# A change to a kernel

A Trainium2 kernel in Tile. Each change is traced through the code before it is run; then its result is given, and at the end why.

## The inputs

From the reference program:

~~~python
D_MODEL = 1024
BATCH = 1
SEQ = 256
DEPTH = 2
M_HEADS = 4
M_QK_DIM = 128
M_V_DIM = 256
M_QK_WIDTH = M_HEADS * M_QK_DIM
M_V_WIDTH = M_HEADS * M_V_DIM
M_CHUNK = 64
CONV_K = 4
A_Q_HEADS = 16
A_KV_HEADS = 4
A_HEAD_DIM = 64
A_GROUP = A_Q_HEADS // A_KV_HEADS
A_Q_WIDTH = A_Q_HEADS * A_HEAD_DIM
A_KV_WIDTH = A_KV_HEADS * A_HEAD_DIM
WINDOW = 128
N_BUCKETS = 32
MAX_DISTANCE = 128
D_FF = 4 * D_MODEL
EPS = 1e-6
IN_SIZES = (2 * M_QK_WIDTH, M_V_WIDTH, M_V_WIDTH, M_HEADS, M_HEADS,
            A_Q_WIDTH, A_KV_WIDTH, A_KV_WIDTH, D_MODEL, D_MODEL)
N_IN = sum(IN_SIZES)
kernel_name = "hybrid_mlstm_swa_sink_t5bias_sqrelu"
_drawn_inputs = setup_inputs
def setup_inputs(seed: int = 0) -> dict:
    key = jax.random.key(seed)
    ks = jax.random.split(key, 20)
    f32 = jnp.float32
    nrm = lambda k, shape, s: jax.random.normal(k, shape, f32) * s
    return {
        "x": nrm(ks[0], (BATCH, SEQ, D_MODEL), 1.0),
        "norm_mix_g": 1.0 + nrm(ks[1], (DEPTH, D_MODEL), 0.05),
        "w_in": nrm(ks[2], (DEPTH, D_MODEL, N_IN), D_MODEL ** -0.5),
        "conv_w": nrm(ks[3], (DEPTH, CONV_K, 2 * M_QK_WIDTH), CONV_K ** -0.5),
        "conv_b": nrm(ks[4], (DEPTH, 2 * M_QK_WIDTH), 0.02),
        "b_igate": nrm(ks[5], (DEPTH, M_HEADS), 0.1),
        "b_fgate": jnp.linspace(3.0, 6.0, M_HEADS, dtype=f32)[None] + nrm(ks[6], (DEPTH, M_HEADS), 0.1),
        "mlstm_norm_g": 1.0 + nrm(ks[7], (DEPTH, M_V_WIDTH), 0.05),
        "attn_sinks": nrm(ks[8], (DEPTH, A_Q_HEADS), 0.5),
        "rel_bias": nrm(ks[9], (N_BUCKETS, A_Q_HEADS), 0.5),
        "w_branch_m": nrm(ks[10], (DEPTH, M_V_WIDTH, D_MODEL), M_V_WIDTH ** -0.5),
        "w_branch_a": nrm(ks[11], (DEPTH, A_Q_WIDTH, D_MODEL), A_Q_WIDTH ** -0.5),
        "w_out": nrm(ks[12], (DEPTH, D_MODEL, D_MODEL), D_MODEL ** -0.5),
        "norm_mlp_g": 1.0 + nrm(ks[13], (DEPTH, D_MODEL), 0.05),
        "w_up": nrm(ks[14], (DEPTH, D_MODEL, D_FF), D_MODEL ** -0.5),
        "w_down": nrm(ks[15], (DEPTH, D_FF, D_MODEL), D_FF ** -0.5),
        "final_norm_g": 1.0 + nrm(ks[16], (D_MODEL,), 0.05),
    }
def setup_inputs(seed=0):
    import zlib
    import numpy as np
    out = dict(_drawn_inputs(seed))
    spreads = {}
    factors = {'conv_b': 8.0, 'b_igate': 64.0, 'mlstm_norm_g': 2.995, 'attn_sinks': 6.683}
    for name, (base, spread) in spreads.items():
        noise = np.random.default_rng([zlib.crc32(name.encode()), seed]).standard_normal(out[name].shape)
        drawn = base * np.exp(spread * noise) if base else spread * noise
        out[name] = __import__('jax').numpy.asarray(drawn.astype(out[name].dtype))
    for name, factor in factors.items():
        out[name] = (out[name] * factor).astype(out[name].dtype)
    return out
~~~

## The kernel

This version passes the check below.

~~~python
import math
from contextlib import ExitStack
import numpy as np
import concourse.bass as bass
import concourse.tile as tile
from concourse import mybir
from concourse._compat import with_exitstack
from concourse.masks import make_identity
F32 = mybir.dt.float32
F32R = mybir.dt.float32r
BF16 = mybir.dt.bfloat16
AF = mybir.ActivationFunctionType
ALU = mybir.AluOpType
P = 128
T = 256
D = 1024
KT = D // P
DEPTH = 2
EPS = 1e-6
N_IN = 6664
MV0, MO0, GATE0, AQ0, AK0, GA0, GB0 = 1024, 2048, 3072, 3080, 4104, 4616, 5640
NEG = -1.0e30
NB_BUCKETS = 32
MAXD = 128
D_FF = 4096
def t5_bucket(n):
    max_exact = NB_BUCKETS // 2
    n = np.maximum(n, 0)
    large = max_exact + (
        np.log(np.maximum(n, 1) / max_exact) / np.log(MAXD / max_exact) * (NB_BUCKETS - max_exact)
    ).astype(np.int32)
    large = np.minimum(large, NB_BUCKETS - 1)
    return np.where(n < max_exact, n, large).astype(np.int32)
@with_exitstack
def trunk(ctx: ExitStack, tc: tile.TileContext, x, norm_mix_g, w_in, conv_w, conv_b, b_igate, b_fgate,
          mlstm_norm_g, attn_sinks, rel_bias, w_branch_m, w_branch_a, w_out, norm_mlp_g, w_up, w_down,
          final_norm_g, out):
    nc = tc.nc
    const = ctx.enter_context(tc.tile_pool(name="const", bufs=1))
    wp = ctx.enter_context(tc.tile_pool(name="wp", bufs=1))
    act = ctx.enter_context(tc.tile_pool(name="act", bufs=1))
    ps = ctx.enter_context(tc.tile_pool(name="ps", bufs=1, space=bass.MemoryType.PSUM))
    dram = ctx.enter_context(tc.tile_pool(name="dram", bufs=1, space=bass.MemoryType.DRAM))
    E = mybir.EngineType
    ctx.enter_context(tc.manual_schedule(engines={E.PE, E.Activation, E.DVE, E.SP, E.Pool}))
    n_names = [0]
    def nm(s):
        n_names[0] += 1
        return f"{s}_{n_names[0]}"
    def psA():
        return ps.tile([P, 512], F32, tag="A", bufs=4, name=nm("pa"))
    def psB():
        return ps.tile([P, 512], F32, tag="B", bufs=4, name=nm("pb"))
    def tmp():
        return act.tile([P, 512], F32, tag="tmp", bufs=4, name=nm("tmp"))
    def small():
        return act.tile([P, 8], F32, tag="small", bufs=32, name=nm("sm"))
    def big8(shape=(P, 2, D), dtype=F32):
        return act.tile(list(shape), dtype, tag="big8", bufs=4, name=nm("b8"))
    def xT_tiles(tag):
        if tag == "big8":
            return big8((P, KT, T), F32R), big8((P, KT, T), F32R)
        return (act.tile([P, KT, T], F32R, tag=tag + "h", bufs=1, name=nm("xh")),
                act.tile([P, KT, T], F32R, tag=tag + "l", bufs=1, name=nm("xl")))
    N_RAW, N_SPL, AHEAD = 4, 7, 4
    pieces, pc, last_use, raws = [], {}, {}, {}
    n_dma, n_split = [0], [0]
    def piece(w, kt, c0):
        def load(raw):
            nc.sync.dma_start(raw[:, :1024], w[kt * P : (kt + 1) * P, c0 : c0 + 1024])
        pieces.append((load, 1024))
        return len(pieces) - 1
    def half_piece(w, k2, c0):
        def load(raw):
            nc.sync.dma_start(raw[:, :1024].rearrange("p (k c) -> p k c", k=2),
                              w[k2 * 256 : (k2 + 1) * 256, c0 : c0 + 512].rearrange("(k p) c -> p k c", p=P))
        pieces.append((load, 1024))
        return len(pieces) - 1
    def kv_piece(w, k2):
        def load(raw):
            rv = raw.rearrange("p (k c) -> p k c", k=2)
            wv = w[k2 * 256 : (k2 + 1) * 256, :].rearrange("(k p) c -> p k c", p=P)
            nc.sync.dma_start(rv[:, :, 0:512], wv[:, :, AK0 : AK0 + 512])
            nc.sync.dma_start(rv[:, :, 512:520], wv[:, :, GATE0 : GATE0 + 8])
        pieces.append((load, 1040))
        return len(pieces) - 1
    def pump_dma():
        j = n_dma[0]
        if j < len(pieces):
            raws[j] = wp.tile([P, 1040], F32, tag="raw", bufs=N_RAW, name=nm("raw"))
            pieces[j][0](raws[j])
            n_dma[0] += 1
    los = []
    def pump_lo():
        for j in los:
            raw, n = raws.pop(j), pieces[j][1]
            hi, lo = pc[j]
            nc.vector.tensor_tensor(lo[:, :n], raw[:, :n], hi[:, :n].bitcast(F32), op=ALU.subtract)
            pump_dma()
        los.clear()
    def pump_lo_part(a, b):
        for j in los:
            hi, lo = pc[j]
            nc.vector.tensor_tensor(lo[:, a:b], raws[j][:, a:b], hi[:, a:b].bitcast(F32), op=ALU.subtract)
    def pump_lo_done():
        for j in los:
            raws.pop(j)
            pump_dma()
        los.clear()
    def pump_hi(s, target):
        while n_split[0] <= min(target, len(pieces) - 1):
            j = n_split[0]
            if j >= N_SPL and last_use[j - N_SPL] >= s:
                return
            if j not in raws:
                return
            raw, n = raws[j], pieces[j][1]
            hi = wp.tile([P, 1040], F32R, tag="hi", bufs=N_SPL, name=nm("hi"))
            lo = wp.tile([P, 1040], F32R, tag="lo", bufs=N_SPL, name=nm("lo"))
            nc.scalar.copy(hi[:, :n], raw[:, :n])
            pc[j] = (hi, lo)
            los.append(j)
            n_split[0] += 1
    def pump_split(s, target):
        while True:
            n0 = n_split[0]
            pump_hi(s, target)
            pump_lo()
            if n_split[0] == n0:
                return
    slots = []
    side = {}
    def slot(units, post=()):
        slots.append((units, list(post)))
        i = len(slots) - 1
        for need, _ in units:
            for p_ in need:
                last_use[p_] = i
        return i
    late, limits, tails = {}, {}, {}
    def at(i, f):
        side.setdefault(i, []).append(f)
    last = {}
    def at_last(i, f):
        last.setdefault(i, []).append(f)
    def at_late(i, f):
        late.setdefault(i, []).append(f)
    def run_slots():
        for s, (units, post) in enumerate(slots):
            for f in side.get(s, ()):
                f()
            need = [p_ for n, _ in units for p_ in n]
            target = (max(need) if need else n_split[0] - 1 - AHEAD) + AHEAD
            target = min(target, limits.get(s, target))
            pump_hi(s, target)
            for f in late.get(s, ()):
                f()
            pump_lo()
            pump_split(s, target)
            for f in last.get(s, ()):
                f()
            for _, emit in units:
                emit()
            for f in post:
                f()
    def xs(st, key, xT, pid, kt, tt, hf, first, last, w0=0, n=512):
        def emit():
            xh, xl = st[xT]
            wh, wl = pc[pid]
            b = st[key][:, :n]
            s = slice(tt * P, (tt + 1) * P)
            c = slice(w0 + hf * 512, w0 + hf * 512 + n)
            nc.tensor.matmul(b, xh[:, kt, s], wh[:, c], start=first, stop=False)
            nc.tensor.matmul(b, xh[:, kt, s], wl[:, c], start=False, stop=False)
            nc.tensor.matmul(b, xl[:, kt, s], wh[:, c], start=False, stop=last)
        return ([pid], emit)
    def ws(st, key, half, xT, pid, kt, wc, first, last):
        def emit():
            xh, xl = st[xT]
            wh, wl = pc[pid]
            o = st[key][:, half * T : (half + 1) * T]
            c = slice(wc, wc + P)
            nc.tensor.matmul(o, wh[:, c], xh[:, kt, :], start=first and half == 0, stop=False, skip_group_check=True)
            nc.tensor.matmul(o, wh[:, c], xl[:, kt, :], start=False, stop=False, skip_group_check=True)
            nc.tensor.matmul(o, wl[:, c], xh[:, kt, :], start=False, stop=last, skip_group_check=True)
        return ([pid], emit)
    def call(f):
        return ([], f)
    def xs_group(st, bkey, xT, w, c0, head="k", tail="k", k0=0, first=True, last=True, alloc=True):
        pid = [piece(w, k0 + k, c0) for k in range(8)]
        start = len(slots)
        tails[start] = tail
        def u(k, tt, hf):
            return xs(st, (bkey, tt, hf), xT, pid[k], k, tt, hf, first and k == 0, last and k == 7)
        for g, order in ((0, head), (4, tail)):
            ks = range(g, g + 4)
            if order == "k":
                sl = [[u(k, tt, hf) for tt in (0, 1) for hf in (0, 1)] for k in ks]
            elif order == "t":
                sl = [[u(k, tt, hf) for k in kk for hf in (0, 1)] for tt in (0, 1) for kk in (ks[:2], ks[2:])]
            elif order == "th":
                sl = [[u(k, tt, hf) for k in ks] for tt in (0, 1) for hf in (0, 1)]
            elif order == "ht":
                sl = [[u(k, tt, hf) for k in ks] for hf in (0, 1) for tt in (0, 1)]
            for x_ in sl:
                slot(x_)
        if alloc:
            at(start, lambda: st.update({(bkey, tt, hf): psA() for tt in (0, 1) for hf in (0, 1)}))
        return start
    def ws_slot(st, bkey, xT, w, kt, c0, alloc=psA):
        pid = piece(w, kt, c0)
        i = slot([ws(st, (bkey, m // 2), m % 2, xT, pid, kt, m * P, kt == 0, kt == KT - 1) for m in range(8)])
        if kt == 0:
            at(i, lambda: st.update({(bkey, m): alloc() for m in range(4)}))
        return i
    def ws_group(st, bkey, xT, w, c0, tail="b", head="k"):
        start = len(slots)
        tails[start] = tail
        pid = [piece(w, kt, c0) for kt in range(KT)]
        def u(k, b, hf):
            return ws(st, (bkey, b), hf, xT, pid[k], k, (2 * b + hf) * P, k == 0, k == KT - 1)
        for g, order in ((0, head), (4, tail)):
            ks = range(g, g + 4)
            if order == "k":
                for k in ks:
                    slot([u(k, b, hf) for b in range(4) for hf in range(2)])
            elif order == "p":
                for kk in (ks[:2], ks[2:]):
                    for bb in ((0, 1), (2, 3)):
                        slot([u(k, b, hf) for b in bb for k in kk for hf in range(2)])
            else:
                for b in range(4):
                    slot([u(k, b, hf) for k in ks for hf in range(2)])
        at(start, lambda: st.update({(bkey, b): psA() for b in range(4)}))
        return start
    def after(i, f):
        slots[i][1].append(f)
    def by_bank(s, f):
        for i, (tt, hf) in enumerate(((0, 0), (0, 1), (1, 0), (1, 1))):
            after(s + 4 + i if tails[s] != "k" else s + 7, lambda tt=tt, hf=hf: f(tt, hf))
    def by_ws_bank(s, f):
        for b in range(4):
            after(s + 4 + b if tails[s] != "k" else s + 7, lambda b=b: f(b))
    def evac_split(pt, hi, lo, scale=None):
        if scale is None:
            nc.scalar.copy(hi, pt)
            nc.vector.tensor_tensor(lo, pt, hi.bitcast(F32), op=ALU.subtract)
        else:
            nc.scalar.activation(hi, pt, AF.Copy, scale=scale)
            nc.vector.scalar_tensor_tensor(lo, pt, scale, hi.bitcast(F32), op0=ALU.mult, op1=ALU.subtract)
    def transpose_half(src, xT, tt, hf, scale=None):
        pt = psB()
        for j in range(4):
            nc.tensor.transpose(pt[:, j * P : (j + 1) * P], src[:, j * P : (j + 1) * P], ident)
        s = (slice(None), slice(4 * hf, 4 * hf + 4), slice(tt * P, (tt + 1) * P))
        evac_split(pt.rearrange("p (k t) -> p k t", k=4), xT[0][s], xT[1][s], scale)
    def hc(hf):
        return slice(hf * 512, (hf + 1) * 512)
    class Norm:
        def __init__(self, tt):
            self.tt = tt
            self.ss = small()
            self.xn = {}
        def square(self, hf, eng="act"):
            j = tmp()
            xs_ = X[:, self.tt, hc(hf)]
            a = self.ss[:, hf : hf + 1]
            if eng == "act":
                nc.scalar.activation(j, xs_, AF.Square, scale=1.0 / 32, accum_out=a)
            else:
                nc.vector.tensor_tensor_reduce(j, xs_, xs_, 1.0 / D, 0.0, op0=ALU.mult, op1=ALU.add, accum_out=a)
        def rstd(self):
            ms, self.r = small(), small()
            nc.vector.tensor_scalar(ms[:, :1], self.ss[:, 0:1], EPS, self.ss[:, 1:2], op0=ALU.add, op1=ALU.add)
            nc.gpsimd.tensor_tensor(self.r[:, :1], ms[:, :1], mhalf[:, :1], op=ALU.pow)
        def scale(self, hf, g):
            self.xn[hf] = tmp()
            nc.vector.scalar_tensor_tensor(self.xn[hf], X[:, self.tt, hc(hf)], self.r[:, :1], g(hf), op0=ALU.mult,
                                           op1=ALU.mult)
        def tr(self, hf, xT):
            transpose_half(self.xn[hf], xT, self.tt, hf)
    X = const.tile([P, 2, D], F32, name="X")
    xv = x[0].rearrange("(t p) d -> p t d", p=P)
    gtiles = {}
    def load_g(key, src):
        t = act.tile([P, D], F32, tag="g", bufs=1, name=nm("g"))
        nc.gpsimd.dma_start(t, src.partition_broadcast(P))
        gtiles[key] = t
    def g_of(key):
        return lambda hf: gtiles[key][:, hc(hf)]
    ident = const.tile([P, P], F32, name="ident")
    identb = const.tile([P, P], BF16, name="identb")
    mhalf = const.tile([P, 1], F32, name="mhalf")
    ones = const.tile([P, 1], F32, name="ones")
    mask = const.tile([P, P], BF16, name="mask")
    sel = const.tile([P, 4], F32R, name="sel")
    Rs = const.tile([P, 384], F32R, name="Rs")
    cw = const.tile([P, 80], F32, name="cw")
    gb_bias = const.tile([P, 2, 8], F32, name="gb_bias")
    sink = const.tile([P, 2, 16], F32, name="sink")
    nsink = const.tile([P, 2, 16], F32, name="nsink")
    biasT = const.tile([P, 16, T], F32, name="biasT")
    vm = const.tile([P, 2, 4, 257], F32, name="vm")
    S0 = {}
    N_WARM = (26, 16, 8)
    def small_loads():
        S0["b8"] = big8()
        rows = S0["rows"] = S0["b8"][:80, 0, 0:P]
        rb = S0["rb"] = const.tile([NB_BUCKETS, 16], F32, name="rb")
        nc.sync.dma_start(rb, rel_bias)
        for l in range(DEPTH):
            nc.sync.dma_start(gb_bias[:, l, 0:4], b_igate[l].partition_broadcast(P))
            nc.sync.dma_start(gb_bias[:, l, 4:8], b_fgate[l].partition_broadcast(P))
            nc.sync.dma_start(sink[:, l, :], attn_sinks[l].partition_broadcast(P))
            nc.sync.dma_start(rows[40 * l : 40 * l + 32, :], conv_w[l].rearrange("j (m c) -> (j m) c", c=P))
            nc.sync.dma_start(rows[40 * l + 32 : 40 * l + 40, :], conv_b[l].rearrange("(m c) -> m c", c=P))
    def setup_start():
        grow = big8()[:8, 0, 0:P]
        nc.sync.dma_start(X[:, 0, 0:512], xv[:, 0, 0:512])
        nc.sync.dma_start(X[:, 0, 512:], xv[:, 0, 512:])
        nc.sync.dma_start(grow, norm_mix_g[0].rearrange("(k c) -> k c", c=P))
        for i in range(N_RAW):
            if i == 3:
                nc.sync.dma_start(X[:, 1, :], xv[:, 1, :])
            pump_dma()
        small_loads()
        nc.vector.memset(mhalf, -0.5)
        nc.vector.memset(ones, 1.0)
        j = small()
        nc.scalar.activation(j[:, 0:1], mhalf, AF.Exp)
        make_identity(nc, ident)
        nc.vector.memset(mask, 0.0)
        pw = psA()
        for _ in range(N_WARM[0]):
            nc.tensor.matmul(pw[:, :P], mask, mask, start=True, stop=True)
        pg = psA()
        nc.tensor.transpose(pg[:, :8], grow, ident[:8, :8])
        S0["gcol"] = const.tile([P, KT], F32, name="gcol")
        S0["pg"], S0["pw"] = pg, pw
        for _ in range(N_WARM[1]):
            nc.tensor.matmul(pw[:, :P], mask, mask, start=True, stop=True)
    def setup_small():
        nc.vector.tensor_copy(identb, ident)
        nc.gpsimd.affine_select(
            out=mask, in_=mask, pattern=[[1, P]], compare_op=ALU.is_ge, fill=NEG, base=0, channel_multiplier=-1)
        nc.gpsimd.memset(vm[:, :, :, 256:257], 1.0)
        z = tmp()
        nc.gpsimd.memset(z, 0.0)
        nc.scalar.copy(Rs, z[:, 0:384])
        for r in (0, 32):
            nc.gpsimd.affine_select(out=z[r : r + 32, 0:4], in_=z[r : r + 32, 0:4], pattern=[[-1, 4]],
                                    compare_op=ALU.not_equal, fill=1.0, base=0, channel_multiplier=1)
        nc.scalar.copy(sel, z[:, 0:4])
    def setup_cols():
        pt = psB()
        nc.tensor.transpose(pt[:, :80], S0["rows"], ident[:80, :80])
        nc.vector.tensor_copy(cw, pt[:, :80])
        pt = psB()
        nc.tensor.transpose(pt[:16, :NB_BUCKETS], S0["rb"], ident[:NB_BUCKETS, :NB_BUCKETS])
        nc.vector.tensor_scalar(nsink, sink, -1.0, None, op0=ALU.mult)
        rbT = const.tile([16, NB_BUCKETS], F32, name="rbT")
        nc.vector.tensor_scalar(rbT, pt[:16, :NB_BUCKETS], -1.0, None, op0=ALU.mult)
        Et = S0["b8"][:16, 1, 0:384]
        nc.gpsimd.memset(Et, -NEG)
        bk = t5_bucket(np.arange(P))
        nc.gpsimd.tensor_copy(Et[:, 127 : 127 + 16], rbT[:, 0:16])
        for b in range(16, NB_BUCKETS):
            idx = np.nonzero(bk == b)[0]
            if len(idx):
                lo, n = int(idx[0]), len(idx)
                nc.gpsimd.tensor_copy(Et[:, 127 + lo : 127 + lo + n], rbT[:, b : b + 1].to_broadcast([16, n]))
        ed = dram.tile([16, 384], F32, name="ed")
        nc.gpsimd.dma_start(ed, Et)
        S0["ed"], S0["tz"] = ed, [big8((P, 8, T)) for _ in range(2)]
    def load_bias(q):
        ed, tz = S0["ed"], S0["tz"][q // 2][:, q % 2 * 4 : q % 2 * 4 + 4, :]
        nc.sync.dma_start(tz, bass.AP(ed.tensor, ed.offset + q * 4 * 384, [[1, P], [384, 4], [1, T]]))
    def setup_bias(q):
        tz = S0["tz"][q // 2]
        rev = bass.AP(tz.tensor, tz.offset + (q % 2) * 4 * T + T - 1, [list(tz.ap[0]), [T, 4], [-1, T]])
        nc.scalar.copy(biasT[:, 4 * q : 4 * q + 4, :], rev)
    def boundary(st_prev, bkey, prev, st, xkey, nxt, gkey, xtag):
        def add(tt, hf):
            nc.vector.tensor_tensor(X[:, tt, hc(hf)], X[:, tt, hc(hf)], st_prev[(bkey, tt, hf)], op=ALU.add)
        N = {}
        def s0():
            N[0] = Norm(0)
            add(0, 0)
            N[0].square(0)
        def s1():
            add(0, 1)
            N[0].square(1)
            N[0].rstd()
            N[0].scale(0, g_of(gkey))
            N[0].scale(1, g_of(gkey))
        def s2():
            N[1] = Norm(1)
            add(1, 0)
        after(prev, s0)
        after(prev + 1, s1)
        after(prev + 2, s2)
        def mid(hf):
            if hf == 0:
                st[xkey] = xT_tiles(xtag)
            N[0].tr(hf, st[xkey])
        slots[prev + 3][0].insert(2, call(lambda: mid(0)))
        slots[prev + 3][0].insert(4, call(lambda: mid(1)))
        k3 = slots[nxt + 1][0][-1][0][0]
        def s3():
            add(1, 1)
            N[1].square(0)
            pump_hi(nxt, k3)
            N[1].square(1)
            pump_lo_part(0, 512)
            N[1].rstd()
            pump_lo_part(512, 1024)
            pump_lo_done()
            N[1].scale(0, g_of(gkey))
            N[1].scale(1, g_of(gkey))
        after(prev + 3, s3)
        limits[nxt] = limits[nxt + 1] = k3
        slots[nxt + 1][0].insert(2, call(lambda: N[1].tr(0, st[xkey])))
        slots[nxt + 1][0].insert(4, call(lambda: N[1].tr(1, st[xkey])))
    def first_norm(st, xtag, nxt):
        xh, xl = st["hT"] = xT_tiles(xtag)
        N = [Norm(0), Norm(1)]
        gcol, xn, pts = S0["gcol"], {}, {}
        def scale(tt, hf):
            xn[tt, hf] = tmp()
            nc.vector.tensor_scalar(xn[tt, hf], X[:, tt, hc(hf)], N[tt].r[:, :1], None, op0=ALU.mult)
        def tr(tt, hf):
            pts[tt, hf] = psB()
            for j in range(4):
                nc.tensor.transpose(pts[tt, hf][:, j * P : (j + 1) * P], xn[tt, hf][:, j * P : (j + 1) * P], ident)
        def hi(tt, ks):
            for k in ks:
                nc.scalar.activation(xh[:, k, tt * P : (tt + 1) * P], pts[tt, k // 4][:, k % 4 * P : (k % 4 + 1) * P],
                                     AF.Copy, scale=gcol[:, k : k + 1])
        def lo(tt, ks):
            for k in ks:
                s = slice(tt * P, (tt + 1) * P)
                nc.vector.scalar_tensor_tensor(xl[:, k, s], pts[tt, k // 4][:, k % 4 * P : (k % 4 + 1) * P],
                                               gcol[:, k : k + 1], xh[:, k, s].bitcast(F32), op0=ALU.mult,
                                               op1=ALU.subtract)
        N[0].square(0)
        N[0].square(1, "dve")
        N[0].rstd()
        nc.scalar.copy(gcol, S0["pg"][:, :8])
        pump_hi(0, 0)
        scale(0, 0)
        tr(0, 0)
        for _ in range(N_WARM[2]):
            nc.tensor.matmul(S0["pw"][:, :P], mask, mask, start=True, stop=True)
        pump_lo_part(0, 512)
        hi(0, (0, 1))
        lo(0, (0, 1))
        pump_lo_part(512, 1024)
        pump_lo_done()
        pump_hi(0, 1)
        hi(0, (2, 3))
        pump_lo()
        lo(0, (2, 3))
        pump_hi(0, 2)
        N[1].square(0)
        N[1].square(1)
        pump_lo()
        N[1].rstd()
        scale(0, 1)
        pump_hi(0, 3)
        scale(1, 0)
        pump_lo()
        scale(1, 1)
        def tr_all(tt, hf):
            tr(tt, hf)
            hi(tt, range(4 * hf, 4 * hf + 4))
            lo(tt, range(4 * hf, 4 * hf + 4))
        for i in range(4):
            limits[nxt + i] = 3 + max(0, i - 1)
        slots[nxt + 1][0].insert(2, call(lambda: tr_all(1, 0)))
        slots[nxt + 2][0].insert(1, call(lambda: tr_all(0, 1)))
        slots[nxt + 2][0].insert(4, call(lambda: tr_all(1, 1)))
    def mixer(l, ta, tb):
        w = w_in[l]
        st = {}
        s_mv = xs_group(st, "mv", "hT", w, MV0, head="t")
        def mv_evac(tt, hf):
            o = vm[:, tt, 2 * hf : 2 * hf + 2, 0:256]
            i = st[("mv", tt, hf)].rearrange("p (h c) -> p h c", h=2)
            if hf:
                nc.vector.tensor_copy(o, i)
            else:
                nc.scalar.copy(o, i)
        by_bank(s_mv, mv_evac)
        s_kv = len(slots)
        for k2 in range(4):
            pid = kv_piece(w, k2)
            units = []
            for kk in range(2):
                kt, w0 = 2 * k2 + kk, kk * 520
                f, e = kt == 0, kt == 7
                units += [ws(st, "kk", m, "hT", pid, kt, w0 + m * P, f, e) for m in range(2)]
                units += [xs(st, ("kv", tt), "hT", pid, kt, tt, 0, f, e, w0=w0 + 256, n=264) for tt in range(2)]
            slot(units)
        at(s_kv, lambda: st.update({("kv", 0): psA(), ("kv", 1): psA(), "kk": psA()}))
        def kv_evac():
            va = st["va"] = act.tile([P, 2, 256], F32, tag="va", bufs=1, name=nm("va"))
            gt = st["gt"] = act.tile([P, 2, 8], F32, tag="gt", bufs=1, name=nm("gt"))
            st["kraw"] = tmp()
            nc.scalar.copy(st["kraw"], st["kk"])
            for tt in range(2):
                nc.vector.tensor_tensor(gt[:, tt, :], st[("kv", tt)][:, 256:264], gb_bias[:, l, :], op=ALU.add)
                nc.vector.tensor_copy(va[:, tt, :], st[("kv", tt)][:, 0:256])
        after(s_kv + 3, kv_evac)
        def k_split():
            kh = st["kh"] = act.tile([P, 4, T], F32R, tag="kh", bufs=1, name=nm("kh"))
            kl = st["kl"] = act.tile([P, 4, T], F32R, tag="kl", bufs=1, name=nm("kl"))
            kr = st["kraw"].rearrange("p (a t) -> p a t", a=2)
            for par in range(2):
                src = kr[par * 64 : par * 64 + 64]
                own, oth = slice(par * 64, par * 64 + 64), slice(64 - par * 64, 128 - par * 64)
                khv, klv = (t[:, 2 * par : 2 * par + 2, :] for t in (kh, kl))
                for d in (own, oth):
                    nc.scalar.copy(khv[d], src)
                    nc.gpsimd.tensor_tensor(klv[d], src, khv[own].bitcast(F32), op=ALU.subtract)
        s_aq = ws_group(st, "aq", "hT", w, AQ0)
        def aq_evac(i):
            if i % 2 == 0:
                st[("q", i // 2)] = big8((P, 8, T), F32R)
            t = st[("q", i // 2)].rearrange("p (b a) t -> p b a t", b=2)
            bi = st[("aq", i)].rearrange("p (m t) -> p m t", m=2)
            h0 = 2 * (i % 2)
            for par in range(2):
                r = slice(par * 64, par * 64 + 64)
                nc.scalar.activation(t[r, par, h0 : h0 + 2, :], bi[r], AF.Copy, scale=-0.125)
            for par in range(2):
                r, o = slice(par * 64, par * 64 + 64), slice(64 - par * 64, 128 - par * 64)
                nc.vector.scalar_tensor_tensor(t[o, par, h0 : h0 + 2, :], bi[r], -0.125,
                                               t[r, par, h0 : h0 + 2, :].bitcast(F32), op0=ALU.mult,
                                               op1=ALU.subtract)
        for i in range(4):
            after(s_aq + (4 + i if tails[s_aq] != "k" else 7), lambda i=i: aq_evac(i))
        at(s_aq + 1, k_split)
        def s24():
            return act.tile([P, 2, 4], F32, tag="small", bufs=32, name=nm("sm"))
        def gates1():
            gt = st["gt"]
            f = gt[:, :, 4:8]
            e, z, z2, q, mn, a1, a2, a3 = (s24() for _ in range(8))
            g = nc.gpsimd
            nc.vector.scalar_tensor_tensor(a1, f, -1.0, f, op0=ALU.mult, op1=ALU.min)
            nc.scalar.activation(e, a1, AF.Exp)
            nc.vector.tensor_scalar(mn, f, 0.0, None, op0=ALU.min)
            g.tensor_scalar(a2, e, 2.0, None, op0=ALU.add)
            nc.vector.reciprocal(a3, a2)
            g.tensor_tensor(z, e, a3, op=ALU.mult)
            g.tensor_tensor(z2, z, z, op=ALU.mult)
            g.tensor_scalar(q, z2, 1.0 / 15, 1.0 / 13, op0=ALU.mult, op1=ALU.add)
            for k in (11, 9, 7, 5, 3, 1):
                qm, qn = s24(), s24()
                g.tensor_tensor(qm, q, z2, op=ALU.mult)
                g.tensor_scalar(qn, qm, 1.0 / k, None, op0=ALU.add)
                q = qn
            qm, qn = s24(), s24()
            g.tensor_tensor(qm, q, z, op=ALU.mult)
            g.tensor_scalar(qn, qm, -2.0, None, op0=ALU.mult)
            lf = st["lf"] = act.tile([P, 2, 4], F32, tag="lf", bufs=1, name=nm("lf"))
            g.tensor_tensor(lf, qn, mn, op=ALU.add)
        def gates2():
            pg = psB()
            for tt in range(2):
                nc.tensor.transpose(pg[:4, tt * P : (tt + 1) * P], st["lf"][:, tt, :], ident)
                nc.tensor.transpose(pg[:4, T + tt * P : T + (tt + 1) * P], st["gt"][:, tt, 0:4], ident)
            G = big8((P, 4, 512))
            LT, R = G[:4, 0, :], G[:4, 3, 0:384]
            nc.vector.tensor_copy(LT, pg[:4, :])
            B, A, M, NMr = G[:4, 1, 0:T], G[:4, 1, T:], G[:4, 2, 0:T], G[:4, 2, T:]
            st["gv"] = (R, B, A, M, NMr)
            for tt in range(2):
                s = slice(tt * P, (tt + 1) * P)
                nc.vector.tensor_tensor_scan(B[:, s], ones[:4, :].to_broadcast([4, P]), LT[:, s], 0.0, op0=ALU.mult, op1=ALU.add)
            nc.vector.tensor_tensor(A, LT[:, T:], B, op=ALU.subtract)
        def gates2b():
            R, B, A, M, NMr = st["gv"]
            m1 = act.tile([4, 1], F32, tag="m1", bufs=1, name=nm("m1"))
            nc.vector.tensor_tensor_scan(M[:, 0:P], A[:, 0:P], A[:, 0:P], 0.0, op0=ALU.max, op1=ALU.max)
            nc.vector.tensor_tensor(m1, B[:, P - 1 : P], M[:, P - 1 : P], op=ALU.add)
            nc.vector.tensor_tensor_scan(M[:, P:T], A[:, P:T], A[:, P:T], m1, op0=ALU.max, op1=ALU.max)
        def gates2c():
            R, B, A, M, NMr = st["gv"]
            nc.vector.tensor_scalar(R[:, 0:P], M[:, 0:P], -1.0, None, op0=ALU.mult)
            nc.vector.tensor_scalar(R[:, P : 2 * P], M[:, P:T], -1.0, B[:, P - 1 : P], op0=ALU.mult, op1=ALU.add)
            nc.vector.tensor_scalar(R[:, 2 * P :], M[:, P:T], -1.0, None, op0=ALU.mult)
            nc.vector.scalar_tensor_tensor(NMr, B, -1.0, M, op0=ALU.mult, op1=ALU.subtract)
            nc.scalar.copy(Rs[0:4, :], R)
            nc.vector.tensor_tensor(Rs[32:36, :], R, Rs[0:4, :].bitcast(F32), op=ALU.subtract)
            st["A"], st["NMr"] = A, NMr
        def gates3():
            pc_ = psB()
            for tt in range(2):
                s = slice(tt * P, (tt + 1) * P)
                nc.tensor.transpose(pc_[:, tt * 8 : tt * 8 + 4], st["A"][:, s], ident[:4, :4])
                nc.tensor.transpose(pc_[:, tt * 8 + 4 : tt * 8 + 8], st["NMr"][:, s], ident[:4, :4])
            cols = st["cols"] = act.tile([P, 2, 8], F32, tag="cols", bufs=1, name=nm("cols"))
            guard = st["guard"] = act.tile([P, 2, 4], F32, tag="guard", bufs=1, name=nm("guard"))
            pcv = pc_[:, :16].rearrange("p (t c) -> p t c", t=2)
            nc.vector.tensor_copy(cols, pcv)
            nc.scalar.activation(guard, pcv[:, :, 4:8], AF.Exp)
        at_late(s_aq + 1, gates1)
        at_last(s_aq + 8, gates2)
        at_last(s_aq + 9, gates2b)
        at_last(s_aq + 10, gates2c)
        at(s_aq + 14, gates3)
        s_qk = ws_group(st, "qk", "hT", w, 0, tail="k", head="p")
        def cwc(j, m):
            return cw[:, 40 * l + j * 8 + m : 40 * l + j * 8 + m + 1]
        def qk_evac(i):
            if i == 0:
                st["raw"] = big8((P, 8, T))
                st["qkT"] = big8((P, 8, T))
            b = st[("qk", i)].rearrange("p (m t) -> p m t", m=2)
            o = st["raw"][:, 2 * i : 2 * i + 2, :]
            if i % 2:
                nc.vector.tensor_copy(o, b)
            else:
                nc.scalar.copy(o, b)
        for i in range(4):
            after(s_qk + (4 + i if tails[s_qk] != "k" else 7), lambda i=i: qk_evac(i))
        def conv(m):
            raw, y = st["raw"], st["qkT"]
            for s in (1, 2, 3):
                nc.vector.scalar_tensor_tensor(y[:, m, s:], raw[:, m, : T - s], cwc(3 - s, m), y[:, m, s:],
                                               op0=ALU.mult, op1=ALU.add)
        def conv0(m):
            raw, y = st["raw"], st["qkT"]
            nc.scalar.activation(y[:, m, :], raw[:, m, :], AF.Identity, bias=cwc(4, m), scale=cwc(3, m))
        def silu(i):
            y = st["qkT"][:, 2 * i : 2 * i + 2, :]
            th = tmp().rearrange("p (m t) -> p m t", m=2)
            nc.scalar.activation(th, y, AF.Tanh, scale=0.5)
            nc.vector.scalar_tensor_tensor(y, th, 1.0, y, op0=ALU.add, op1=ALU.mult)
        s_mo = xs_group(st, "mo", "hT", w, MO0, tail="th")
        for m in range(8):
            at_last(s_mo + 2 * m, lambda m=m: conv0(m))
            at_late(s_mo + 2 * m + 1, lambda m=m: conv(m))
        s_gb = None
        def mo_evac(tt, hf):
            if (tt, hf) == (0, 0):
                st["mo_t"] = big8()
            nc.scalar.activation(st["mo_t"][:, tt, hc(hf)], st[("mo", tt, hf)], AF.Tanh, scale=0.5)
        by_bank(s_mo, mo_evac)
        def mo_g(tt, hf):
            o = st["mo_t"][:, tt, hc(hf)]
            nc.vector.scalar_tensor_tensor(o, o, 1.0, gtiles["gm"][:, hc(hf)], op0=ALU.add, op1=ALU.mult)
        def gate(key, c0):
            s = ws_group(st, key, "hT", w, c0, tail="k")
            def evac(b):
                if b == 0:
                    st[key + "_t"] = big8((P, 4, 512))
                nc.scalar.activation(st[key + "_t"][:, b, :], st[(key, b)], AF.Tanh, scale=0.5)
            by_ws_bank(s, evac)
            return s
        s_gb = gate("gb", GB0)
        s_ga = gate("ga", GA0)
        for i in range(4):
            at_late(s_mo + 4 * i + 6, lambda i=i: silu(i))
            at_last(s_gb + i, lambda i=i: mo_g(i // 2, i % 2))
        s_ba = ws_group(st, "ba", "haT", w_branch_a[l], 0)
        def ba_evac(b):
            if b == 0:
                st["y"] = big8((P, 4, 512))
            nc.vector.scalar_tensor_tensor(st["y"][:, b, :], st["gb_t"][:, b, :], 1.0, st[("ba", b)],
                                           op0=ALU.add, op1=ALU.mult)
        by_ws_bank(s_ba, ba_evac)
        def att1(h):
            g = h // 4
            q, kh, kl = st[("q", h // 8)][:, h % 2 * 4 + h % 8 // 2, :], st["kh"], st["kl"]
            gk = g % 2 * 2 + g // 2
            sp = psB()
            nc.tensor.matmul(sp[:, 0:P], q[:, 0:P], kh[:, gk, 0:P], start=True, stop=False, skip_group_check=True)
            nc.tensor.matmul(sp[:, 0:P], q[:, 0:P], kl[:, gk, 0:P], start=False, stop=True, skip_group_check=True)
            nc.tensor.matmul(sp[:, P : 3 * P], q[:, P:T], kh[:, gk, :], start=False, stop=False, skip_group_check=True)
            nc.tensor.matmul(sp[:, P : 3 * P], q[:, P:T], kl[:, gk, :], start=False, stop=True, skip_group_check=True)
            L = act.tile([P, 384], F32, tag="L", bufs=4, name=nm("L"))
            nmx, sm = small(), small()
            sk, nsk = sink[:, l, h : h + 1], nsink[:, l, h : h + 1]
            nc.vector.tensor_tensor_reduce(L[:, 0:P], sp[:, 0:P], biasT[:, h, P:T], 1.0, nsk, op0=ALU.add,
                                           op1=ALU.min, accum_out=nmx[:, 0:1])
            nc.vector.tensor_tensor_reduce(L[:, P:384], sp[:, P:384], biasT[:, h, :], 1.0, nsk, op0=ALU.add,
                                           op1=ALU.min, accum_out=nmx[:, 1:2])
            nc.scalar.activation(L[:, 0:P], L[:, 0:P], AF.Exp, scale=-1.0, bias=nmx[:, 0:1], accum_out=sm[:, 0:1])
            nc.scalar.activation(L[:, P:384], L[:, P:384], AF.Exp, scale=-1.0, bias=nmx[:, 1:2], accum_out=sm[:, 1:2])
            nc.scalar.activation(sm[:, 2:4], nmx[:, 0:2], AF.Exp, bias=sk)
            st[("att", h)] = (L, sm)
        def att2(h):
            L, sm = st[("att", h)]
            dn = small()
            nc.vector.tensor_tensor(dn[:, 0:2], sm[:, 0:2], sm[:, 2:4], op=ALU.add)
            nc.vector.reciprocal(dn[:, 2:4], dn[:, 0:2])
            nc.gpsimd.tensor_scalar(L[:, 0:P], L[:, 0:P], dn[:, 2:3], None, op0=ALU.mult)
            nc.gpsimd.tensor_scalar(L[:, P:384], L[:, P:384], dn[:, 3:4], None, op0=ALU.mult)
        def att3(h):
            L, _ = st[("att", h)]
            tp = psB()
            for j in range(3):
                nc.tensor.transpose(tp[:, j * P : (j + 1) * P], L[:, j * P : (j + 1) * P], ident)
            PT = act.tile([P, 384], F32, tag="PT", bufs=4, name=nm("PT"))
            if h in (0, 14):
                nc.vector.tensor_copy(PT, tp[:, 0:384])
            else:
                nc.scalar.copy(PT, tp[:, 0:384])
            st[("att", h)] = PT
        def att4(h0):
            g = h0 // 4
            if h0 == 0:
                st["haT"] = xT_tiles(tb)
            st["pv"] = psB()
            pv, va, haT = st["pv"], st["va"], st["haT"]
            vs = slice(g * 64, (g + 1) * 64)
            for h in range(h0, h0 + 4):
                c = slice((h % 4 // 2) * T, (h % 4 // 2 + 1) * T)
                hs = slice((h % 2) * 64, (h % 2) * 64 + 64)
                o, PT = pv[hs, c], st[("att", h)]
                nc.tensor.matmul(o, va[:, 0, vs], PT[:, 0:T], start=(h < h0 + 2), stop=False, skip_group_check=True)
                nc.tensor.matmul(o[:, P:T], va[:, 1, vs], PT[:, T:384], start=False, stop=True, skip_group_check=True)
            evac_split(pv.rearrange("p (m t) -> p m t", m=2), haT[0][:, 2 * g : 2 * g + 2, :],
                       haT[1][:, 2 * g : 2 * g + 2, :])
        heads_at = (2, 3, 3, 4, 5, 6, 6, 7, 8, 9, 10, 12, 14, 20, 20, 22)
        for h in range(16):
            at_late(s_qk + heads_at[h], lambda h=h: att1(h))
        steps = [(heads_at[h] + j, 4 - j, f, h) for h in range(16) for j, f in ((1, att2), (3, att3))]
        steps += [(heads_at[h + 3] + 4, 0, att4, h) for h in range(0, 16, 4)]
        for i, _, f, h in sorted(steps, key=lambda t: (t[0], t[1], t[3])):
            at(s_qk + i, lambda f=f, h=h: f(h))
        sc = 0.25 * 128.0 ** -0.5
        def mem1(h):
            cols, qk = st["cols"], st["qkT"]
            pw = psB()
            nc.tensor.matmul(pw[:, :384], sel[:, h : h + 1].to_broadcast([P, P]), Rs, start=True, stop=False,
                             skip_group_check=True)
            nc.tensor.matmul(pw[:, 0:P], identb, mask, start=False, stop=False, skip_group_check=True)
            nc.tensor.matmul(pw[:, T:384], identb, mask, start=False, stop=True, skip_group_check=True)
            W = act.tile([P, 384], F32, tag="L", bufs=4, name=nm("W"))
            nc.scalar.activation(W[:, 0:T], pw[:, 0:T], AF.Exp, bias=cols[:, 0, h : h + 1])
            nc.scalar.activation(W[:, T:384], pw[:, T:384], AF.Exp, bias=cols[:, 1, h : h + 1])
            sp = psB()
            nc.tensor.matmul(sp[:, 0:T], qk[:, 4 + h, 0:P], qk[:, h, :], start=True, stop=True,
                             skip_group_check=True)
            nc.tensor.matmul(sp[:, T:384], qk[:, 4 + h, P:T], qk[:, h, P:T], start=False, stop=True,
                             skip_group_check=True)
            nc.vector.scalar_tensor_tensor(W, sp[:, :384], sc, W, op0=ALU.mult, op1=ALU.mult)
            st[("W", h)] = W
        def mem2(h):
            W, guard, mo = st[("W", h)], st["guard"], st["mo_t"]
            pns = []
            for tt in range(2):
                pn = psB()
                nc.tensor.matmul(pn[:, :257], W[:, tt * P : (tt + 1) * P], vm[:, 0, h, :], start=True, stop=(tt == 0))
                if tt:
                    nc.tensor.matmul(pn[:, :257], W[:, T:384], vm[:, 1, h, :], start=False, stop=True)
                pns.append(pn)
            rr, s2, rs = small(), small(), small()
            for tt in range(2):
                pn, dd = pns[tt], small()
                nc.vector.tensor_scalar(dd[:, 1:2], pn[:, 256:257], -1.0, guard[:, tt, h : h + 1], op0=ALU.mult,
                                        op1=ALU.max)
                nc.vector.tensor_scalar(dd[:, 0:1], pn[:, 256:257], dd[:, 1:2], None, op0=ALU.max)
                nc.vector.reciprocal(rr[:, tt : tt + 1], dd[:, 0:1])
                j = tmp()
                nc.scalar.activation(j[:, :256], pn[:, :256], AF.Square, scale=rr[:, tt : tt + 1],
                                     accum_out=s2[:, tt : tt + 1])
            nc.vector.tensor_scalar(s2[:, 2:4], s2[:, 0:2], 4.0 / 256, 4.0 * EPS, op0=ALU.mult, op1=ALU.add)
            nc.gpsimd.tensor_tensor(rs[:, 0:2], s2[:, 2:4], mhalf.to_broadcast([P, 2]), op=ALU.pow)
            st[("mem", h)] = (pns, rr, rs)
        def mem3(h):
            pns, rr, rs = st[("mem", h)]
            mo = st["mo_t"]
            nc.vector.tensor_tensor(rs[:, 2:4], rs[:, 0:2], rr[:, 0:2], op=ALU.mult)
            for tt in range(2):
                o = mo[:, tt, h * 256 : (h + 1) * 256]
                nc.vector.scalar_tensor_tensor(o, pns[tt][:, :256], rs[:, 2 + tt : 3 + tt], o, op0=ALU.mult,
                                               op1=ALU.mult)
        for h in range(4):
            at(s_ga + 2 * h + 1, lambda h=h: mem1(h))
            at_late(s_ga + 2 * h + 2, lambda h=h: mem2(h))
            at(s_ga + 2 * h + 4, lambda h=h: mem3(h))
        def hm_tr(tt, hf):
            if (tt, hf) == (0, 0):
                st["hmT"] = xT_tiles(ta)
            transpose_half(st["mo_t"][:, tt, hc(hf)], st["hmT"], tt, hf)
        for i in range(4):
            at(s_ba + (1, 3, 4, 5)[i], lambda i=i: hm_tr(i // 2, i % 2))
        s_bm = ws_group(st, "bm", "hmT", w_branch_m[l], 0)
        def y_part(b):
            if b == 0:
                st["yT"] = xT_tiles(tb)
            t, yy = tmp(), st["y"][:, b, :]
            nc.vector.scalar_tensor_tensor(t, st["ga_t"][:, b, :], 1.0, st[("bm", b)], op0=ALU.add, op1=ALU.mult)
            nc.vector.tensor_tensor(yy, yy, t, op=ALU.add)
            evac_split(yy.rearrange("p (m t) -> p m t", m=2), st["yT"][0][:, 2 * b : 2 * b + 2, :],
                       st["yT"][1][:, 2 * b : 2 * b + 2, :], scale=0.5)
        by_ws_bank(s_bm, y_part)
        s_wo = xs_group(st, "wo", "yT", w_out[l], 0, tail="th")
        at(s_kv, lambda: load_g("gm", mlstm_norm_g[l]))
        at_late(s_ga + 3, lambda: load_g("mlp", norm_mlp_g[l]))
        return st, s_mv, s_wo
    def mlp(l, ta, tb):
        st = {}
        NCH = D_FF // D
        s_u0 = len(slots)
        pid = [half_piece(w_up[l], k2, 0) for k2 in range(4)]
        for tt in range(2):
            for kk in (0, 2):
                slot([xs(st, ("u0", tt), "h2", pid[k2], 2 * k2 + j, tt, j, k2 + j == 0, k2 + j == 4)
                      for k2 in (kk, kk + 1) for j in range(2)])
        pid = [half_piece(w_up[l], k2, 512) for k2 in range(4)]
        for k2 in range(4):
            slot([ws(st, ("u0b", b // 2), b % 2, "h2", pid[k2], 2 * k2 + j, j * 512 + b * P, k2 + j == 0, k2 + j == 4)
                  for j in range(2) for b in range(4)])
        at(s_u0, lambda: st.update({("u0", 0): psA(), ("u0", 1): psA(), ("u0b", 0): psA(), ("u0b", 1): psA()}))
        us = {}
        def relu_sq(src):
            r = tmp()
            nc.scalar.activation(r, src, AF.Relu)
            nc.vector.scalar_tensor_tensor(r, src, 0.0, r, op0=ALU.max, op1=ALU.mult)
            return r
        def u0_tok(tt):
            st[("u0s", tt)] = relu_sq(st[("u0", tt)])
        def u0_ch():
            sq = [relu_sq(st[("u0b", b)]) for b in range(2)]
            for b in range(2):
                s = (slice(None), slice(4 + 2 * b, 6 + 2 * b), slice(None))
                evac_split(sq[b].rearrange("p (m t) -> p m t", m=2), *(x_[s] for x_ in st[("u", 0)]))
        def u0_tr(tt):
            if tt == 0:
                st[("u", 0)] = xT_tiles(tb)
            transpose_half(st[("u0s", tt)], st[("u", 0)], tt, 0)
        def u_evac(c):
            u = st[("u", c)] = xT_tiles(tb if c % 2 == 0 else "big8")
            sq = [relu_sq(st[(f"u{c}", i)]) for i in range(4)]
            for i in range(4):
                sv = sq[i].rearrange("p (m t) -> p m t", m=2)
                evac_split(sv, u[0][:, 2 * i : 2 * i + 2, :], u[1][:, 2 * i : 2 * i + 2, :])
        def U(j):
            c, kt = 1 + j // 8, j % 8
            i = ws_slot(st, f"u{c}", "h2", w_up[l], kt, c * D, alloc=psB)
            if kt == 7:
                after(i, lambda: u_evac(c))
            return i
        def Dn(j):
            c, kt = j // 8, j % 8
            pid = piece(w_down[l], j, 0)
            ends = l + 1 == DEPTH and j == 27
            return slot([xs(st, ("d", tt, hf), ("u", c), pid, kt, tt, hf, j == 0, ends and tt == 1 and hf == 1)
                         for tt in (0, 1) for hf in (0, 1)])
        for tt in range(2):
            after(s_u0 + 1 + 2 * tt, lambda tt=tt: u0_tok(tt))
            at_late(s_u0 + 5 + tt, lambda tt=tt: u0_tr(tt))
        after(s_u0 + 7, u0_ch)
        for j in range(4):
            U(j)
        for j in range(28):
            i = Dn(j)
            if j == 0:
                at(i, lambda: st.update({("d", tt, hf): psA() for tt in (0, 1) for hf in (0, 1)}))
            if j < 20:
                U(4 + j)
        pid = [piece(w_down[l], 28 + k, 0) for k in range(4)]
        s_t = len(slots)
        for tt in (0, 1):
            for hf in (0, 1):
                if l + 1 == DEPTH and tt and hf:
                    at(len(slots), lambda: st.update({("e", e): psB() for e in range(2)}))
                    for e in range(2):
                        slot([xs(st, ("e", e), ("u", 3), pid[k], 4 + k, tt, hf, k == 0, k == 3, w0=256 * e, n=256)
                              for k in range(4)])
                else:
                    slot([xs(st, ("d", tt, hf), ("u", 3), pid[k], 4 + k, tt, hf, False, k == 3) for k in range(4)])
        if l + 1 < DEPTH:
            at(s_t - 12, lambda: load_g("mix", norm_mix_g[l + 1]))
        else:
            at(s_t - 12, lambda: load_g("fin", final_norm_g))
        return st, s_u0, s_t
    prev = None
    firsts = []
    for l in range(DEPTH):
        ta, tb = "xa", "xb"
        stm, s_mv, s_wo = mixer(l, ta, tb)
        if prev is None:
            firsts = (stm, ta, s_mv)
        else:
            boundary(prev[0], "d", prev[1], stm, "hT", s_mv, "mix", ta)
        stp, s_u0, s_t = mlp(l, ta, tb)
        boundary(stm, "wo", s_wo + 4, stp, "h2", s_u0, "mlp", ta)
        prev = (stp, s_t)
        if l == 0:
            at(s_mv + 2, setup_small)
            at(s_mv + 4, setup_cols)
            for q in range(4):
                at(s_mv + 12 + q, lambda q=q: load_bias(q))
                at(s_mv + 18 + q, lambda q=q: setup_bias(q))
    stp, s_t = prev
    ov = out[0].rearrange("(t p) d -> p t d", p=P)
    def fin0(hf):
        xx = X[:, 0, hc(hf)]
        nc.vector.tensor_tensor(xx, xx, stp[("d", 0, hf)], op=ALU.add)
        if hf == 0:
            S0["fn"] = Norm(0)
        n = S0["fn"]
        n.square(hf)
        if hf:
            for h2 in (0, 1):
                xx = X[:, 0, hc(h2)]
                nc.vector.tensor_tensor(xx, xx, gtiles["fin"][:, hc(h2)], op=ALU.mult)
                if h2 == 0:
                    n.rstd()
            o = tmp()
            nc.scalar.activation(o, X[:, 0, hc(0)], AF.Copy, scale=n.r[:, :1])
            nc.scalar.dma_start(ov[:, 0, hc(0)], o)
            o = tmp()
            nc.vector.tensor_scalar(o, X[:, 0, hc(1)], n.r[:, :1], None, op0=ALU.mult)
            nc.sync.dma_start(ov[:, 0, hc(1)], o)
    def fin1(part):
        a, b = ((0, 512), (512, 768), (768, 1024))[part]
        xx, d = X[:, 1, a:b], stp[("e", part - 1) if part else ("d", 1, 0)]
        if part == 0:
            S0["ss"] = small()
            nc.vector.tensor_tensor(X[:, 1, 512:], X[:, 1, 512:], stp[("d", 1, 1)], op=ALU.add)
        ss = S0["ss"]
        nc.vector.tensor_tensor(xx, xx, d[:, : b - a], op=ALU.add)
        j = tmp()
        nc.scalar.activation(j[:, : b - a], xx, AF.Square, scale=1.0 / 32, accum_out=ss[:, part : part + 1])
        if part == 1:
            nc.vector.tensor_scalar(ss[:, 3:4], ss[:, 0:1], EPS, ss[:, 1:2], op0=ALU.add, op1=ALU.add)
        if part < 2:
            nc.vector.tensor_tensor(xx, xx, gtiles["fin"][:, a:b], op=ALU.mult)
            return
        ms, r = small(), small()
        nc.vector.tensor_tensor(ms[:, :1], ss[:, 2:3], ss[:, 3:4], op=ALU.add)
        nc.gpsimd.tensor_tensor(r[:, :1], ms[:, :1], mhalf[:, :1], op=ALU.pow)
        o = tmp()
        nc.scalar.activation(o[:, :384], X[:, 1, 0:384], AF.Copy, scale=r[:, :1])
        nc.scalar.dma_start(ov[:, 1, 0:384], o[:, :384])
        o = big8()[:, 0, :]
        nc.vector.scalar_tensor_tensor(o[:, 768:1024], xx, r[:, :1], gtiles["fin"][:, a:b], op0=ALU.mult, op1=ALU.mult)
        nc.vector.tensor_scalar(o[:, 384:768], X[:, 1, 384:768], r[:, :1], None, op0=ALU.mult)
        nc.sync.dma_start(ov[:, 1, 384:1024], o[:, 384:1024])
    for hf in range(2):
        after(s_t + hf, lambda hf=hf: fin0(hf))
    for part in range(3):
        after(s_t + 2 + part, lambda part=part: fin1(part))
    setup_start()
    first_norm(*firsts)
    run_slots()
_INS = ["x", "norm_mix_g", "w_in", "conv_w", "conv_b", "b_igate", "b_fgate", "mlstm_norm_g", "attn_sinks",
        "rel_bias", "w_branch_m", "w_branch_a", "w_out", "norm_mlp_g", "w_up", "w_down", "final_norm_g"]
def kernel(**inputs):
    import concourse.bacc as bacc
    from concourse.bass_utils import run_bass_kernel_spmd
    nc = bacc.Bacc("TRN2", target_bir_lowering=False, num_devices=1)
    arrays, args = {}, []
    for name in _INS:
        a = np.ascontiguousarray(inputs[name])
        arrays[f"in_{name}"] = a
        args.append(nc.dram_tensor(f"in_{name}", a.shape, mybir.dt.from_np(a.dtype), kind="ExternalInput").ap())
    args.append(nc.dram_tensor("out_0", (1, T, D), F32, kind="ExternalOutput").ap())
    with tile.TileContext(nc) as tc:
        trunk(tc, *args)
    r = run_bass_kernel_spmd(nc, [arrays], core_ids=[0])
    return r.results[0]["out_0"]
~~~

## The check

Each version is built for the chip and then run in the instruction-level simulator with its race detector on. The run must end, and the outputs must be finite and agree with the reference within bounds. A version can fail by a data race, a semaphore race, a deadlock, NaN or inf, wrong values, a read of memory that it has not written, or a refusal by the build. The simulator fills memory that was never written with NaN and refuses most reads of bytes that still belong to an earlier tile. Tile gives a tile its slot at its first write; tiles of one tag take their slots in the order in which the code first writes them, while other ready work may be reordered; a deadlock over slots is found when the kernel is built.

## Change 1, to the kernel above

~~~diff
--- before.py
+++ after.py
@@ -609,7 +609,7 @@
         at_last(s_aq + 8, gates2)
         at_last(s_aq + 9, gates2b)
         at_last(s_aq + 10, gates2c)
-        at(s_aq + 14, gates3)
+        at(s_aq + 25, gates3)
         s_qk = ws_group(st, "qk", "hT", w, 0, tail="k", head="p")
         def cwc(j, m):
             return cw[:, 40 * l + j * 8 + m : 40 * l + j * 8 + m + 1]
~~~

### Trace

1. The diff has one hunk. `at(s_aq + 14, gates3)` becomes `at(s_aq + 25, gates3)`. It moves two transposes of `st["A"]` and two of `st["NMr"]` into a `psB()` bank, one copy to `cols`, and one Exp to `guard`. Tags touched: "B", "cols", "guard", and, through the later read of `A` and `NMr`, "big8" (bufs=4). No shape or index changes.

2. Slot numbers in layer 0. Every `ws_group` and `xs_group` here makes 8 slots. With a = `s_aq`: `s_qk` = a+8, `s_mo` = a+16, `s_gb` = a+24, `s_ga` = a+32, `s_ba` = a+40. The old call ran at the start of `s_qk`+6; the new one runs at the start of `s_gb`+1.

3. Are `cols` and `guard` still written before their first read? `mem1(0)` sits at `s_ga + 1` = a+33 and reads `cols`; `mem2(0)` reads `guard` at a+34. The writer at a+25 comes first in the code and under the same names. This closes.

4. Are `A` and `NMr` still intact at a+25? Both are views of `G = big8((P, 4, 512))`, made in `gates2` at the end of a+8. `gates2b` and `gates2c` finish them at a+9 and a+10. Tile holds the slot until the last accessor, so the bytes are not overwritten; the price is that `G` keeps its big8 slot from a+8 to a+25 rather than to a+14. The question becomes whether four slots suffice.

5. big8 tiles in order of first write: grow, `S0["b8"]`, two `tz`, then `q0` (`aq_evac(0)`, after a+4), `q1` (after a+6), `G` (a+8), `raw` and `qkT` (`qk_evac(0)`, after a+15), `mo_t` (`mo_evac(0, 0)`, after `s_mo`+4 = a+20, since the tail is "th"), `gb_t` (after a+31). The `tz` tiles are last read by `setup_bias` at `s_mv`+18..21 = a+6..a+9, so `G` and `raw` can take their slots.

6. Last reads. `q0` serves heads 0 to 7; `heads_at[7]` = 7 gives `att1(7)` late in a+15, ahead of the post that makes `qkT`, so `qkT` gets that slot. `q1` serves heads 8 to 15; `heads_at[15]` = 22 gives a+30. `raw` is read until `conv(7)`, late in `s_mo`+15 = a+31. `qkT` is read by `mem1` through a+39.

7. State at a+20 when `mo_t` asks for a slot: `q1` (to a+30), `raw` (to a+31), `qkT` (to beyond a+33), `G`. In the earlier version `G` had ended at a+14 and gave its slot. Now `G` ends only with the transposes at a+25, so all four slots are held.

8. Can the first write of `mo_t` simply wait? It is `nc.scalar.activation(st["mo_t"][:, tt, hc(hf)], st[("mo", tt, hf)], AF.Tanh, scale=0.5)`, the only reader of bank `("mo", 0, 0)`. That bank belongs to tag "A", bufs=4, and the four mo tiles fill the tag. At slot a+24, `at(start, ... psA() ...)` makes four gb banks, and the first matmul of that slot's own units writes `("gb", 0)`. It needs a mo bank freed, and all four go through `mo_evac`, whose destination is `mo_t`. So that matmul waits on the Tanh.

9. Can the transposes of `gates3` get past it? `manual_schedule` names PE, Activation, DVE, SP and Pool, so each queue keeps the code's order. The Trainium skill (PSUM page) also states that TensorE matmuls start and complete in program order. The transposes are emitted at the start of a+25, after all of a+24's matmuls. Cycle: Tanh into `mo_t` needs `G` released; `G` needs the transposes; they sit behind gb matmuls; these need a mo bank; the bank needs the Tanh.

10. Does another release break the cycle? `q1` needs `att1(13)` to `att1(15)`, at a+28 and a+30, with PE matmuls behind a+24. `raw` needs `conv0(7)` on ScalarE at a+30, behind the blocked Tanh. `qkT` ends later still. Neither helps.

11. Weighing: the values, names and shapes stay sound; the lifetime of `G` is the fault. The cycle follows from slot counts and queue order in layer 0 and does not depend on timing. The one doubt is whether queue order could be relaxed, since transposes hoisted above a+24 would dissolve the cycle; `manual_schedule` over all engines speaks against it. The forecast is a deadlock over big8 slots, found at build.

Verdict before the run: it deadlocks (chance of passing: 4 in 100).

### Result

The version deadlocked.

~~~text
DeadlockException: Deadlock detected!
Tile b8_290_1620 (needed by I-1621, InstActivation from kernel.py::649) is waiting for a slot of tag 'big8' of pool 'act' (bufs=4); all of that tag's slots are held by b8_145_898, b8_160_960, b8_227_1367, b8_228_1368.
Tile raw_311_1728 (needed by I-1729, InstDMACopy from kernel.py::70) is waiting for a slot of tag 'raw' of pool 'wp' (bufs=4); all of that tag's slots are held by raw_274_1556, raw_287_1599, raw_288_1602, raw_289_1605.
If the tiles on a line above must be live at the same time, raise bufs= for their tag or give some of them another tag.
  line 966, in kernel: with tile.TileContext(nc) as tc:
~~~

## Trying a fix

Steps 5 to 9 already found this. `b8_290_1620` fits `mo_t`, whose Tanh is I-1621; the holders fit `q1`, `G`, `raw` and `qkT`, in number order. The raw line is likely knock-on. One repair is to end `G` before `mo_evac(0, 0)`; SBUF is too full for a fifth slot.

~~~diff
--- before.py
+++ after.py
@@ -610,5 +610,5 @@
         at_last(s_aq + 9, gates2b)
         at_last(s_aq + 10, gates2c)
-        at(s_aq + 25, gates3)
+        at(s_aq + 20, gates3)
         s_qk = ws_group(st, "qk", "hT", w, 0, tail="k", head="p")
         def cwc(j, m):
~~~

At the start of a+20 the transposes precede the post that first writes `mo_t`, so `G` frees its slot in time, still six slots later than before the change. At a+15 `G`, `q1`, `raw` and `qkT` make exactly four, since `att1(7)` has ended `q0`. The new position draws a "B" bank whose earlier users all have their readers emitted before it, and `cols` is still ready for a+33. The remaining risk is a miscounted big8 tile in layer 1. Chance of passing: 94 in 100.

The patched version passed the check.

The pass confirms that `G`'s longer life was the fault and that its slot is free in time at `s_aq + 20`. It tests neither `G`'s lifetime at later positions nor the fifth-slot claim, and the patched version was not run on a chip. The patch cures the cycle, giving up five of the eleven added slots. "At a+15 `G`, `q1`, `raw` and `qkT` make exactly four" is early for `qkT`: `conv0(0)` first writes it at a+16.

## Why change 1 failed

The deciding rule comes from the check's terms and the code: a tag with `bufs=4` admits a fifth tile once the last reader of one holder can run, and with queues in code order that reader must not stand behind work that needs the fifth tile's first write. Before the change, `at(s_aq + 14, gates3)` put the transposes ahead of the first Tanh into `mo_t`.

On a chip. The build stops while the instructions are being ordered, so no program exists and nothing reaches a chip.

The trace in hindsight. Three details are false, and none bears on the verdict. Step 5 puts the first write of `qkT` in `qk_evac(0)` after s_aq+15, but that call only makes the tile; `conv0(0)` first writes it at s_aq+16. Step 4 has `gates2b` and `gates2c` finish `A` and `NMr`, but `A` is already finished in `gates2`, and `gates2b` writes neither; it writes `M`, from which `gates2c` makes `NMr`. Step 4 also puts `gates2` at the end of s_aq+8, but `run_slots` runs what `at_last` registers before that slot's matmuls. Steps 7 to 9 decided it, and their counts hold.

Step 9 rested partly on an assumption, that `manual_schedule` keeps each queue in code order. The deadlock is consistent with it, and so is the pass of the patched version, which changes only where `gates3` is emitted. That settles the doubt left in step 11 as far as this case needs. The trace did not foresee the second waiting tag, `raw`; it was no second fault, since the patched version passed with that tag untouched.

To carry over. When the last reader of a tile from a shared tag is moved later, list that tag's live tiles at each later first write, and check whether the moved reader is queued behind work that needs that write.
